# A change to a kernel

A Trainium2 kernel in Tile for eight cores. Each change is traced through the code before it is run; then its result is given, and at the end why.

## The inputs

From the reference program:

~~~python
D_MODEL = 1024
BATCH = 1
SEQ = 1024
DEPTH = 1
MEM_LEN = 256
FOX_HEAD_DIM = 64
FOX_WIDTH = D_MODEL // 2
FOX_HEADS = FOX_WIDTH // FOX_HEAD_DIM
HGRN_KDIM = 128
HGRN_VDIM = 128
HGRN_WIDTH = D_MODEL - FOX_WIDTH
HGRN_HEADS = HGRN_WIDTH // HGRN_VDIM
IN_COLS = 3 * FOX_WIDTH + FOX_HEADS + 4 * HGRN_WIDTH
XATTN_HEADS = 4
XATTN_HEAD_DIM = D_MODEL // XATTN_HEADS
D_FF = 2816
CONV_WIDTH = 3
Q_BLOCK = 128
HGRN_CHUNK = 64
LN_EPS = 1e-5
RMS_EPS = 1e-6
ALPHA = (2.0 * DEPTH) ** 0.25
BETA = (8.0 * DEPTH) ** -0.25
kernel_name = 'hymba_fox_hgrn2_convffn_deepnorm'
_drawn_inputs = setup_float32
def setup_float32(seed: int = 0) -> dict:
    key = jax.random.key(0)
    ks = jax.random.split(key, 24)
    f32 = jnp.float32
    nrm = lambda k, shp, s: jax.random.normal(k, shp, f32) * s
    d_is = D_MODEL ** -0.5
    col_scale = jnp.concatenate([
        jnp.ones((2 * FOX_WIDTH,), f32), jnp.full((FOX_WIDTH,), BETA, f32),
        jnp.ones((FOX_HEADS + 2 * HGRN_WIDTH,), f32), jnp.full((HGRN_WIDTH,), BETA, f32),
        jnp.ones((HGRN_WIDTH,), f32)])
    kv_scale = jnp.concatenate([jnp.ones((D_MODEL,), f32), jnp.full((D_MODEL,), BETA, f32)])
    return {
        'x': nrm(ks[0], (BATCH, SEQ, D_MODEL), 1.0),
        'mem': nrm(ks[1], (BATCH, MEM_LEN, D_MODEL), 1.0),
        'w_in': nrm(ks[2], (DEPTH, D_MODEL, IN_COLS), d_is) * col_scale,
        'b_fox_f': jax.random.uniform(ks[3], (DEPTH, FOX_HEADS), f32, 1.0, 4.0),
        'hgrn_lb_logits': nrm(ks[4], (DEPTH + 1, HGRN_WIDTH), 0.5),
        'hgrn_norm_g': 1.0 + nrm(ks[5], (DEPTH, HGRN_WIDTH), 0.02),
        'w_out': nrm(ks[6], (DEPTH, D_MODEL, D_MODEL), d_is * BETA),
        'ln1_g': 1.0 + nrm(ks[7], (DEPTH, D_MODEL), 0.02),
        'ln1_b': nrm(ks[8], (DEPTH, D_MODEL), 0.02),
        'xa_wq': nrm(ks[9], (DEPTH, D_MODEL, D_MODEL), d_is),
        'xa_wkv': nrm(ks[10], (DEPTH, D_MODEL, 2 * D_MODEL), d_is) * kv_scale,
        'xa_wo': nrm(ks[11], (DEPTH, D_MODEL, D_MODEL), d_is * BETA),
        'ln2_g': 1.0 + nrm(ks[12], (DEPTH, D_MODEL), 0.02),
        'ln2_b': nrm(ks[13], (DEPTH, D_MODEL), 0.02),
        'ffn_w_up': nrm(ks[14], (DEPTH, D_MODEL, 2 * D_FF), d_is),
        'ffn_conv_w': nrm(ks[15], (DEPTH, CONV_WIDTH, 2 * D_FF), CONV_WIDTH ** -0.5),
        'ffn_conv_b': nrm(ks[16], (DEPTH, 2 * D_FF), 0.02),
        'ffn_w_down': nrm(ks[17], (DEPTH, D_FF, D_MODEL), D_FF ** -0.5 * BETA),
        'ln3_g': 1.0 + nrm(ks[18], (DEPTH, D_MODEL), 0.02),
        'ln3_b': nrm(ks[19], (DEPTH, D_MODEL), 0.02),
    }
def setup_float32(seed=0):
    import zlib
    import numpy as np
    out = dict(_drawn_inputs(seed))
    spreads = {}
    factors = {'hgrn_norm_g': 21.463,
     'ln1_g': 2.74,
     'ln1_b': 2.898,
     'ln2_g': 2.772,
     'ffn_conv_b': 6.77,
     'ln3_g': 8.447,
     'ln3_b': 8.259,
     'ln2_b': 6.306}
    for name, (base, spread) in spreads.items():
        noise = np.random.default_rng([zlib.crc32(name.encode()), seed]).standard_normal(out[name].shape)
        drawn = base * np.exp(spread * noise) if base else spread * noise
        out[name] = __import__('jax').numpy.asarray(drawn.astype(out[name].dtype))
    for name, factor in factors.items():
        out[name] = (out[name] * factor).astype(out[name].dtype)
    return out
def setup_inputs():
    return {k: jnp.asarray(v).astype(jnp.bfloat16) for k, v in setup_float32(0).items()}
~~~

## The kernel

This version passes the check below. Parts that the changes do not touch are left out, as marked.

~~~python
import math
import ml_dtypes
import numpy as np
from concourse import bass, mybir
from concourse.replica_groups import PhysicalAddress, get_dma_mask_from_physical, logical_to_physical_core_id
F = mybir.dt.float32
B = mybir.dt.bfloat16
U16 = mybir.dt.uint16
ACT = mybir.ActivationFunctionType
ALU = mybir.AluOpType
AX = mybir.AxisListType
ALPHA = 2.0 ** 0.25
NEG = -1.0e30
GROUPS = [list(range(8))]
NT = 130
DEPTH = 4
LAG = 8
def input_shard_spec():
    return {}
def _consts():
    i = np.arange(128)
    ident = np.eye(128)
# ... lines 23 to 25 left out
    cb = np.concatenate([ident, cm_qk, cm_qk.T, ident * a_hi, ident * a_lo], axis=1)
# ... lines 27 to 37 left out
def kernel(tc, ins, outs):
# ... lines 39 to 52 left out
    tp = nc.tensor.partition_id()
    V, S, G, T = nc.vector, nc.scalar, nc.gpsimd, nc.tensor
    ET = mybir.EngineType
# ... lines 56 to 58 left out
    def load(out_ap, in_ap):
        d = nc.sync.dma_start(out=out_ap, in_=in_ap)
        if len(bulk) >= DEPTH:
            tc.add_manual_dep(getattr(d, "ins", d), getattr(bulk[-DEPTH], "ins", bulk[-DEPTH]).name, sync_dep, reason="pace loads")
        bulk.append(d)
        return d
    with (
        tc.sbuf_pool(name="pers", bufs=1) as P,
        tc.psum_pool(name="psum", bufs=1) as PS,
        tc.manual_schedule(engines=eng),
    ):
        turn = {}
        def ring(tag, n):
            i = turn.get(tag, 0)
            turn[tag] = i + 1
            return f"{tag}_{i % n}"
        def b1(shape, dtype=F, name="b1"):
            return PS.tile(shape, dtype, name=name, tag=ring("b1", 4), bufs=1)
        def s2(shape, dtype=F, name="s2"):
            return PS.tile(shape, dtype, name=name, tag=ring("s2", 2), bufs=1)
        def warm(n):
            wt = b1([128, 512], name="wt")
            for _ in range(n):
                T.matmul(wt[:], lhsT=ident, rhs=wsrc[:], start=True, stop=True)
        S.preload_act_table_set("sigmoid_and_others")
        cb = P.tile([128, 640], B, name="cb")
        cf = P.tile([128, 272], F, name="cf")
        cu = P.tile([128, 4, 128], U16, name="cu")
        xT = P.tile([128, 8, 1026], B, name="xT", tag="xT")
        kvR = P.tile([128, 8, 512], B, name="kvR")
        sinR = P.tile([128, 8, 128], B, name="sinR", tag="sinR")
        foxR = P.tile([64, 8, NT], B, name="foxR")
        hgR = P.tile([128, 8, NT], B, name="hgR")
        prh = P.tile([128, 3], F, name="prh")
        prm = P.tile([128, 32], F, name="prm")
        cvw = P.tile([128, 4, 44], F, name="cvw")
        onesN = P.tile([128, 128], B, name="onesN")
        onesV = P.tile([128, 128], B, name="onesV")
        eps6 = P.tile([128, 1], F, name="eps6")
        eps5 = P.tile([128, 1], F, name="eps5")
        qz = P.tile([128, 72], B, name="qz")
        xraw = P.tile([128, 8, 1024], B, name="xraw", tag="wup0")
        ident = cb[:, 0:128]
        cm_qk, cm_kq = cb[:, 128:256], cb[:, 256:384]
        aI_hi, aI_lo = cb[:, 384:512], cb[:, 512:640]
        tri_f, ones_f = cf[:, 0:128], cf[:, 128:256]
        wm = {}
        def wmat(name):
            wm[name] = P.tile([128, 8, 1024], B, name=name, tag="wm", bufs=3)
            return wm[name]
        A_cm = tc.sbuf_pool(name="stA", bufs=1, side="left")
        A = A_cm.__enter__()
        A1_cm = tc.sbuf_pool(name="stA1", bufs=1, side="right")
        A1 = A1_cm.__enter__()
        whg = A1.tile([128, 4, 8, 128], B, name="whg")
        wqk = A1.tile([128, 8, 128], B, name="wqk")
        wvf = A1.tile([128, 8, 65], B, name="wvf")
        wkv = A1.tile([128, 8, 256], B, name="wkv")
        memr = A1.tile([128, 2, 1024], B, name="memr")
        bfx = A.tile([128, 1], B, name="bfx")
        pinA = A.tile([3, 128], B, name="pinA")
        pinB = A.tile([32, 128], B, name="pinB")
        cwr = A.tile([44, 4, 128], B, name="cwr")
        def ldx(t):
            nc.sync.dma_start(out=xraw[:, t, :], in_=x_d[t * 128:(t + 1) * 128, :])
        def ldhg(s):
            nc.sync.dma_start(out=whg[:, s], in_=win[:, :, bass.ds(1544 + s * 512 + sph * 128, 128)])
# ... lines 126 to 144 left out
        nc.sync.dma_start(out=cu[:].rearrange("p a b -> p (a b)"), in_=cu_d[:, :])
        for n, src in (("w_out", "w_out"), ("wq", "xa_wq"), ("wo", "xa_wo")):
            w = wmat(n)
            wd = ins[src][0].rearrange("(k p) n -> p k n", p=128)
            for k in range(8):
                load(w[:, k, :], wd[:, k, :])
            if n == "w_out":
                for i, m in enumerate(("ln1_g", "ln1_b", "ln2_g", "ln2_b")):
                    nc.sync.dma_start(out=pinB[i * 8:(i + 1) * 8, :], in_=ins[m][0].rearrange("(k p) -> k p", p=128))
                nc.sync.dma_start(out=cwr[:, 0:3, :], in_=ins["ffn_conv_w"][0].rearrange("c (j p) -> j c p", p=128))
                nc.sync.dma_start(out=cwr[:, 3, :], in_=ins["ffn_conv_b"][0].rearrange("(j p) -> j p", p=128))
        def ldup(w, c0, n, dep=None, ks=range(8)):
            for k in ks:
                d = load(w[:, k, :, 0:n * 128], wup_d[:, k, :, c0 * 128:(c0 + n) * 128])
                if dep is not None and k == ks[0]:
                    tc.add_manual_dep(getattr(d, "ins", d), getattr(dep, "ins", dep).name, sync_dep, reason="exchange first")
        wsrc = P.tile([128, 512], B, name="wsrc")
        G.memset(wsrc[:], 0.0)
        G.memset(xT[:, :, 0:2], 0.0)
        rst = A.tile([128, 512], F, name="rst")
        G.memset(rst[:], 1.0)
        G.memset(rst[:].rearrange("p (c l) -> p c l", l=128)[:, :, 0:1], 0.0)
        qa = A.tile([128, 1024], B, name="qa")
        ka = A.tile([128, 1024], B, name="ka")
# ... lines 169 to 172 left out
        va = A.tile([128, 8, 128], B, name="va")
# ... lines 174 to 179 left out
        qe = A.tile([128, 4, 512], B, name="qe")
        ke = A.tile([128, 4, 512], B, name="ke")
        G.memset(qe[:], 0.0)
        G.memset(ke[:], 0.0)
        foxS = A.tile([64, 8, NT], B, name="foxS")
# ... lines 185 to 194 left out
        wup = [P.tile([128, 8, 2, 512], B, name="wup0", tag="wup0")]
# ... lines 196 to 198 left out
        pp = s2([128, 3], B, name="pp")
        T.transpose(pp[:], pinA[:], ident[0:3, 0:3])
        V.tensor_copy(prh[:], pp[:])
        dlb = A.tile([128, 1], F, name="dlb")
        oml = A.tile([128, 1], F, name="oml")
# ... lines 204 to 208 left out
        sg = A.tile([128, 512], F, name="sg", tag="fa")
        S.activation(sg[:], zp[:], ACT.Sigmoid, scale=-1.0)
        kk = A.tile([128, 512], F, name="kk", tag="kk")
        V.tensor_scalar(kk[:], sg[:], oml[:], None, op0=ALU.mult)
        kkb = A.tile([128, 512], B, name="kkb")
# ... lines 214 to 217 left out
        sgg = A.tile([128, 512], F, name="sgg", tag="fb")
        S.activation(sgg[:], gp[:], ACT.Sigmoid)
        S.preload_act_table_set("natural_log_exp_and_others")
        logf = A.tile([128, 512], F, name="logf", tag="fc")
        S.activation(logf[:], kk[:], ACT.Ln, bias=1.0, scale=-1.0)
        gate = A.tile([128, 512], B, name="gate")
        V.scalar_tensor_tensor(gate[:], gp[:], prh[:, 2:3], sgg[:], op0=ALU.mult, op1=ALU.mult)
        xf = A.tile([128, 8], F, name="xf")
# ... lines 226 to 233 left out
        ab = A.tile([128, 8], F, name="ab")
        V.scalar_tensor_tensor(ab[:], xf[:], -1.0, xf[:], op0=ALU.mult, op1=ALU.max)
        e8 = A.tile([128, 8], F, name="e8")
        S.activation(e8[:], ab[:], ACT.Exp, scale=-1.0)
        l8 = A.tile([128, 8], F, name="l8")
        S.activation(l8[:], e8[:], ACT.Ln, bias=1.0)
        cum = A.tile([128, 512], F, name="cum")
        V.tensor_tensor_scan(cum[:], rst[:], logf[:], 0.0, op0=ALU.mult, op1=ALU.add)
        lf = A.tile([128, 8], F, name="lf")
        V.scalar_tensor_tensor(lf[:], xf[:], 0.0, l8[:], op0=ALU.min, op1=ALU.subtract)
        lfi = A.tile([128, 8], F, name="lfi")
        V.tensor_tensor_scan(lfi[:], ones_f[:, 0:8], lf[:], 0.0, op0=ALU.mult, op1=ALU.add)
        lfx = A.tile([128, 8], F, name="lfx")
        V.tensor_tensor(lfx[:], lfi[:], lf[:], op=ALU.subtract)
        flg = P.tile([128, 2], F, name="flg")
        V.tensor_copy(flg[:, 0:1], cf[:, bass.ds(256 + vp, 1)])
        V.tensor_copy(flg[:, 1:2], cf[:, bass.ds(264 + vp, 1)])
        ev = A.tile([128, 6, 512], F, name="ev")
        ee = A.tile([128, 8, 512], B, name="ee")
        dl = A.tile([128, 4], F, name="dl")
        c4 = cum[:].rearrange("p (c l) -> p c l", l=128)
        def level(li, h, E1):
            cv = cum[:].rearrange("p (n s h) -> p n s h", s=2, h=h)
            dv = ev[:, li, :].rearrange("p (n s h) -> p n s h", s=2, h=h)
            nb = 512 // (2 * h)
            bnd = cv[:, :, 0, h - 1:h].to_broadcast([128, nb, h])
            E1.tensor_tensor(dv[:, :, 0, :], bnd, cv[:, :, 0, :], op=ALU.subtract)
            E1.tensor_tensor(dv[:, :, 1, :], cv[:, :, 1, :], bnd, op=ALU.subtract)
# ... lines 262 to 265 left out
        for hh in range(2):
# ... lines 267 to 270 left out
            if hh == 0:
# ... lines 272 to 274 left out
                nsp = A.tile([128, 3, 8], B, name="nsp")
                nc_ = A.tile([128, 8], F, name="nc_")
                V.tensor_scalar(nc_[:], pcs[:], -1.0, None, op0=ALU.mult)
                V.tensor_copy(nsp[:, 0, :], nc_[:])
                r1 = A.tile([128, 8], F, name="r1")
# ... lines 280 to 293 left out
        mx = A.tile([128, 8], F, name="mx")
        msp = A.tile([128, 2, 8], B, name="msp")
        def rowmax(i):
            n = (i + 1) * 128
            sc = s2([128, 1024], name="sc")
            for c0 in range(0, n, 512):
                c1 = min(n, c0 + 512)
                T.matmul(sc[:, c0:c1], lhsT=qa[0:67, i * 128:n], rhs=ka[0:67, c0:c1], start=True, stop=c1 != n)
            T.matmul(sc[:, n - 128:n], lhsT=ident, rhs=cm_qk, start=False, stop=True)
            V.tensor_reduce(mx[:, i:i + 1], sc[:, 0:n], axis=AX.X, op=ALU.max, negate=True)
        def maxrow(g):
            q4 = slice(g * 4, g * 4 + 4)
            V.tensor_copy(msp[:, 0, q4], mx[:, q4])
            V.tensor_tensor(msp[:, 1, q4], mx[:, q4], msp[:, 0, q4], op=ALU.subtract)
        def maxrow_t(g):
            pr = b1([2, 512], name="pr2")
            for j in range(4):
                T.matmul(pr[:, j * 128:(j + 1) * 128], lhsT=msp[:, :, g * 4 + j], rhs=ident, start=True, stop=True)
            S.copy(qa[96:98, g * 512:(g + 1) * 512], pr[:])
        pTs = {}
        foxdone = []
        def score(qh, kt):
            q0 = qh * 512
            pT = A.tile([128, 512], B, name="pT", tag="pT", bufs=12)
            pTs[qh, kt] = pT
            lo = max(q0, kt * 128)
            w = q0 + 512 - lo
            ps = b1([128, 512], name="ps")
            diag = kt * 128 >= q0
            T.matmul(ps[:, 0:w], lhsT=ka[0:98, kt * 128:(kt + 1) * 128], rhs=qa[0:98, lo:lo + w], start=True, stop=not diag)
            if diag:
                T.matmul(ps[:, 0:128], lhsT=ident, rhs=cm_kq, start=False, stop=True)
            S.activation(pT[:, lo - q0:512], ps[:, 0:w], ACT.Exp)
        pfs = {}
        def pvmul(qh, k0, k1):
            q0 = qh * 512
            nk = 4 * (qh + 1)
            if k0 == 0:
                pfs[qh] = s2([128, 512], name="pf")
            pf = pfs[qh]
            for kt in range(k0, k1):
                lo = max(q0, kt * 128)
                T.matmul(pf[:, lo - q0:512], lhsT=va[:, kt, :], rhs=pTs[qh, kt][:, lo - q0:512], start=(kt == 0), stop=(kt == nk - 1))
        def pvnorm(qh):
            pf = pfs[qh]
            rc = A.tile([64, 512], F, name="rc", tag="fa" if qh == 0 else "fc")
            S.activation(rc[:], pf[64:128, :], ACT.Ln)
            S.activation(rc[:], rc[:], ACT.Exp, scale=-1.0)
            return rc
        def foxout(qh, rc):
            pf = pfs[qh]
            rv = rc[:].rearrange("p (a b) -> p a b", b=128)
            pfv = pf[0:64, :].rearrange("p (a b) -> p a b", b=128)
            V.tensor_tensor(foxS[:, qh * 4:qh * 4 + 4, 2:NT], pfv, rv, op=ALU.mult)
            nx = 4 if qh == 0 else 3
            fd = V.tensor_tensor(foxS[:, qh * 4 + 1:qh * 4 + 1 + nx, 0:2], pfv[:, 0:nx, 126:128], rv[:, 0:nx, 126:128], op=ALU.mult)
            foxdone.append(fd)
        def v4(a, s, h):
            return a.rearrange("p (n s h) -> p n s h", s=2, h=h)[:, :, s, :]
        qb = A.tile([128, 512], B, name="qb")
        kb = A.tile([128, 512], B, name="kb")
        qd = A.tile([128, 512], B, name="qd")
        def kmul(li, h):
            G.tensor_tensor(v4(ke[:, li, :], 0, h), v4(kkb[:], 0, h), v4(ee[:, li, :], 0, h), op=ALU.mult)
        def qmul(li, h):
            G.tensor_tensor(v4(qe[:, li, :], 1, h), v4(hq[:], 1, h), v4(ee[:, li, :], 1, h), op=ALU.mult)
        cc_cm = tc.collective(replica_groups=GROUPS, shared_outs=[kvR[:], sinR[:], foxR[:], hgR[:]], sems=4)
        cc = cc_cm.__enter__()
        phq = b1([128, 512], name="phq")
        def qhproj(k0, k1):
            for k in range(k0, k1):
                T.matmul(phq[:], lhsT=whg[:, 0, k, :], rhs=xT[:, k, bass.ds(th, 512)], start=(k == 0), stop=(k == 7))
        phv = b1([128, 4, 128], name="phv")
        def vproj(i):
            for k in range(8):
                T.matmul(phv[:, i, :], lhsT=xT[:, k, bass.ds(th + i * 128, 128)], rhs=whg[:, 2, k, :], start=(k == 0), stop=(k == 7))
        def dexp(li):
            S.activation(ee[:, li, :], ev[:, li, :], ACT.Exp)
# ... lines 372 to 377 left out
        hq = A.tile([128, 512], B, name="hq")
# ... lines 379 to 386 left out
        kd = A.tile([128, 512], B, name="kd", tag="kd")
# ... lines 388 to 396 left out
        kdT = A.tile([128, 4, 128], B, name="kdT")
# ... lines 398 to 402 left out
        hv = A.tile([128, 4, 128], B, name="hv")
        S.copy(hv[:], phv[:])
        dexp(3)
        kmul(3, 8)
        qmul(3, 8)
        S.activation(ee[:, 6, :], cum[:], ACT.Exp)
        G.tensor_tensor(qd[:], hq[:], ee[:, 6, :], op=ALU.mult)
        dp = A.tile([128, 4], F, name="dp")
        V.tensor_tensor_scan(dp[:], dl[:], rst[:, 0:1].to_broadcast([128, 4]), 1.0, op0=ALU.mult, op1=ALU.add)
        dpf = A.tile([128, 4, 1], F, name="dpf")
        V.tensor_copy(dpf[:, 0:1, 0], flg[:, 1:2])
        V.tensor_scalar(dpf[:, 1:4, 0], dp[:, 0:3], flg[:, 1:2], None, op0=ALU.mult)
        qdp = A.tile([128, 512], B, name="qdp")
        G.tensor_tensor(qdp[:].rearrange("p (c l) -> p c l", l=128), qd[:].rearrange("p (c l) -> p c l", l=128), dpf[:].to_broadcast([128, 4, 128]), op=ALU.mult)
        rowmax(5)
        maxrow_t(0)
        memT = A1.tile([128, 8, 256], B, name="memT")
        ptms = {}
        def memtr(m):
            ptm = b1([128, 8, 128], B, name="ptm")
            for k in range(8):
                T.transpose(ptm[:, k, :], memr[:, m, k * 128:(k + 1) * 128], ident)
            ptms[m] = ptm
        def memcopy(m):
            V.tensor_copy(memT[:, :, m * 128:(m + 1) * 128], ptms[m][:])
        rowmax(6)
        for kt in range(2):
            score(0, kt)
        S.activation(ee[:, 4, :], ev[:, 4, :], ACT.Exp)
        rowmax(7)
        for kt in range(2, 4):
# ... lines 434 to 436 left out
        pu = b1([128, 4, 128], name="pu")
# ... lines 438 to 440 left out
        st = A.tile([128, 4, 128], F, name="st")
# ... lines 442 to 444 left out
        sout = A.tile([128, 128], B, name="sout")
        V.tensor_copy(sout[:], st[:, 3, :])
        i_s = cc.remote_dma_broadcast_einops(sinR[:], sout[:], remote_sem=cc.sems[1], repeat="R p f -> S p R f")
        stb = A.tile([128, 3, 128], B, name="stb")
# ... lines 449 to 455 left out
        sT = A.tile([128, 4, 128], B, name="sT")
# ... lines 457 to 467 left out
        def hscore(li, lh, rh):
            pl = b1([128, 4, 128], name="pl")
            for c in range(4):
                cs = slice(c * 128, (c + 1) * 128)
                T.matmul(pl[:, c, :], lhsT=lh[:, cs], rhs=rh[:, cs], start=True, stop=True)
            V.copy_predicated(sT[:], cu[:, li - 1:li, :].to_broadcast([128, 4, 128]), pl[:])
        foxout(0, rc0)
        score(1, 0)
# ... lines 476 to 482 left out
        memtr(1)
        memcopy(1)
        score(1, 5)
        po = s2([128, 512], name="po")
        T.matmul(po[:], lhsT=wsrc[0:1, 0:128], rhs=wsrc[0:1, :], start=True, stop=False)
        for c in range(4):
            cs = slice(c * 128, (c + 1) * 128)
            T.matmul(po[:, cs], lhsT=hv[:, c, :], rhs=sT[:, c, :], start=False, stop=False)
            if c:
                T.matmul(po[:, cs], lhsT=stb[:, c - 1, :], rhs=qd[:, cs], start=False, stop=False)
        pvmul(1, 2, 5)
        score(1, 6)
        score(1, 7)
        cc.wait_inc(cc.sems[1], i_s, acquire=[sinR[:]])
        T.matmul(po[:], lhsT=sinR[:, bass.ds((tp // 2) * 2, 1), :].rearrange("p a f -> p (a f)"), rhs=qdp[:], start=False, stop=True)
        sq = A.tile([128, 512], B, name="sq", tag="kd")
        S.activation(sq[:], po[:], ACT.Square)
        tg = A.tile([128, 512], F, name="tg", tag="kk")
        V.tensor_tensor(tg[:], po[:], gate[:], op=ALU.mult)
        pvmul(1, 5, 7)
        pss = b1([128, 512], name="pss")
        T.matmul(pss[:], lhsT=onesV[:], rhs=sq[:], start=True, stop=True)
        lr = A.tile([128, 512], F, name="lr", tag="fb")
        S.activation(lr[:], pss[:], ACT.Ln, bias=eps6[:])
        S.activation(lr[:], lr[:], ACT.Exp, scale=-0.5)
        pvmul(1, 7, 8)
        rc1 = pvnorm(1)
        hgS = A.tile([128, 8, NT], B, name="hgS")
        V.tensor_tensor(hgS[:, 0:4, 2:NT], tg[:].rearrange("p (a b) -> p a b", b=128), lr[:].rearrange("p (a b) -> p a b", b=128), op=ALU.mult)
        V.tensor_copy(hgS[:, 4:8, 2:NT], hgS[:, 0:4, 2:NT])
        h5 = hgS[:].rearrange("p (a b) f -> p a b f", a=2)
        G.tensor_copy(h5[:, :, 1:4, 0:2], h5[:, 0:1, 0:3, 128:130].to_broadcast([128, 2, 3, 2]))
        G.tensor_copy(h5[:, :, 0:1, 0:2], h5[:, 0:1, 3:4, 128:130].to_broadcast([128, 2, 1, 2]))
        foxout(1, rc1)
        i_h = cc.remote_dma_broadcast_einops(hgR[:], hgS[:], remote_sem=cc.sems[3], rearrange="R p S f -> S p R f")
        i_f = cc.remote_dma_broadcast_einops(foxR[:], foxS[:], remote_sem=cc.sems[2], rearrange="R p S f -> S p R f")
        pp = b1([128, 32], B, name="pp2")
        T.transpose(pp[:], pinB[:], ident[0:32, 0:32])
        pc = b1([128, 4, 44], B, name="pc")
        for c in range(4):
            T.transpose(pc[:, c, :], cwr[:, c, :], ident[0:44, 0:44])
        S.copy(prm[:], pp[:])
        S.copy(cvw[:], pc[:])
        kvs = P.tile([128, 2, 512], B, name="kvs", tag="sinR")
        pkv = b1([128, 512], name="pkv")
        for k in range(8):
            T.matmul(pkv[:, 0:256], lhsT=wkv[:, k, 0:128], rhs=memT[:, k, :], start=(k == 0), stop=(k == 7))
        for m in range(2):
            for k in range(8):
                T.matmul(pkv[:, 256 + m * 128:384 + m * 128], lhsT=memT[:, k, m * 128:(m + 1) * 128], rhs=wkv[:, k, 128:256], start=(k == 0), stop=(k == 7))
        S.copy(kvs[:, 0, :], pkv[:])
        i_kv = cc.remote_dma_broadcast_einops(kvR[:], kvs[:, 0, :], remote_sem=cc.sems[0], repeat="R p f -> S p R f")
        A1_cm.__exit__(None, None, None)
        E_cm = tc.sbuf_pool(name="stE", bufs=1, side="right", reuse_waits="tile")
        E = E_cm.__enter__()
        cc.wait_inc(cc.sems[3], i_h, acquire=[hgR[:]])
        cc.wait_inc(cc.sems[2], i_f, acquire=[foxR[:]])
        A_cm.__exit__(None, None, None)
        with tc.sbuf_pool(name="stF", bufs=1, side="left", reuse_waits="tile") as R:
            ldup(wup[0], 0, 4, foxdone[-1], range(4, 8))
            for c0 in (4, 10, 16):
                w = (E if c0 == 10 else R).tile([128, 8, 2, 768], B, name=f"wup{c0}")
                wup.append(w)
                ldup(w, c0, 6)
            wdn = []
# ... lines 548 to 552 left out
            g3 = E.tile([128, 1024], B, name="g3")
            b3 = E.tile([128, 1024], B, name="b3")
            nc.sync.dma_start(out=g3[:], in_=ins["ln3_g"][0:1, :].to_broadcast([128, 1024]))
            nc.sync.dma_start(out=b3[:], in_=ins["ln3_b"][0:1, :].to_broadcast([128, 1024]))
            xo = R.tile([128, 8, NT], B, name="xo", tag="xo")
            V.tensor_copy(xo[:], xT[:, :, bass.ds(vp * 128, NT)])
            mixT = R.tile([128, 8, NT], B, name="mixT", tag="mx")
            mixF, mixH = mixT[:, 0:4, :], mixT[:, 4:8, :]
            fv2 = foxR[:].rearrange("p (h s) t -> p h s t", s=2)
            S.copy(mixF[0:64], fv2[:, :, 0, :])
            V.tensor_copy(mixF[64:128], fv2[:, :, 1, :])
            hv2 = hgR[:].rearrange("p (h s) t -> p h s t", s=2)
            V.tensor_copy(mixH[:, :, 2:NT], hv2[:, :, bass.ds(vp // 4, 1), 2:NT].rearrange("p h s t -> p (h s) t"))
            V.tensor_copy(mixH[:, :, 0:2], hv2[:, :, bass.ds(((vp + 7) % 8) // 4, 1), 0:2].rearrange("p h s t -> p (h s) t"))
            mix = [mixT[:, j, :] for j in range(8)]
            BK = ((0, 3), (3, 6), (6, 7), (7, 8))
            def ln_t(w, rhs, resid, gcol, bcol, name, flag=None):
                pre = R.tile([128, 8, 2, NT], B, name="pre", tag="pre")
                res = R.tile([128, 8, NT], B, name=name)
                pst = s2([128, 2, NT], name="pst")
                def stats(lo, hi):
                    for k in range(lo, hi):
                        T.matmul(pst[:], lhsT=onesN[:], rhs=pre[:, k], start=(k == 0), stop=(k == 7))
                for gi, (lo, hi) in enumerate(BK):
                    py = b1([128, 3, NT], name="py")
                    for n in range(lo, hi):
                        for k in range(8):
                            T.matmul(py[:, n - lo, :], lhsT=w[:, k, n * 128:(n + 1) * 128], rhs=rhs[k], start=(k == 0), stop=(k == 7))
                    V.scalar_tensor_tensor(pre[:, lo:hi, 0, :], resid[:, lo:hi, :], ALPHA, py[:, 0:hi - lo, :], op0=ALU.mult, op1=ALU.add)
                    S.activation(pre[:, lo:hi, 1, :], pre[:, lo:hi, 0, :], ACT.Square)
                    if gi:
                        stats(*BK[gi - 1])
                stats(*BK[-1])
                warm(10)
                msq = R.tile([128, NT], F, name="msq", tag="msq")
                S.activation(msq[:], pst[:, 0, :], ACT.Square)
                mb = R.tile([128, 1, NT], B, name="mb", tag="mb")
                S.copy(mb[:, 0, :], pst[:, 0, :])
                var = R.tile([128, NT], F, name="var", tag="var")
                V.tensor_tensor(var[:], pst[:, 1, :], msq[:], op=ALU.subtract)
                rs = R.tile([128, 1, NT], B, name="rs", tag="rs")
                S.activation(var[:], var[:], ACT.Ln, bias=eps5[:])
                S.activation(rs[:, 0, :], var[:], ACT.Exp, scale=-0.5)
                p0 = pre[:, :, 0, :]
                t1 = R.tile([128, 8, NT], B, name="t1", tag="t1")
                V.tensor_tensor(t1[:], p0, mb[:].to_broadcast([128, 8, NT]), op=ALU.subtract)
                def aff(j, e):
                    g, b = prm[:, gcol + j:gcol + j + 1], prm[:, bcol + j:bcol + j + 1]
                    if e is S:
                        S.activation(res[:, j, h0:], t1[:, j, h0:], ACT.Identity, scale=g, bias=b)
                    else:
                        e.tensor_scalar(res[:, j, h0:], t1[:, j, h0:], g, b, op0=ALU.mult, op1=ALU.add)
                h0 = 0 if flag is None else 2
                for h4 in range(2):
                    c = slice(h4 * 4, h4 * 4 + 4)
                    V.tensor_tensor(t1[:, c], t1[:, c], rs[:].to_broadcast([128, 4, NT]), op=ALU.mult)
                if flag is not None:
                    G.tensor_tensor(res[:, :, 0:2], t1[:, :, 0:2], flag[:, 0, :].to_broadcast([128, 8, 2]), op=ALU.mult)
                for j, e in ((0, S), (1, G), (4, V), (2, S), (5, V), (3, G), (6, V), (7, V)):
                    aff(j, e)
                if flag is not None:
                    G.tensor_tensor(res[:, :, 0:2], res[:, :, 0:2], flag[:, 1, :].to_broadcast([128, 8, 2]), op=ALU.add)
                return res
            gbh = R.tile([128, 2, 8, 1], F, name="gbh")
            V.tensor_scalar(gbh[:].rearrange("p a b c -> p (a b c)"), prm[:, 16:32], flg[:, 0:1], None, op0=ALU.mult)
            x1 = ln_t(wm["w_out"], mix, xo, 0, 8, "x1")
            qT = R.tile([128, 8, NT], B, name="qT", tag="xo")
            lgs = [b1([128, 2, 256], name=f"lg{a}") for a in range(2)]
            def qproj(lo, hi):
                py = s2([128, 4, 256], name="pyq")
                for n in range(lo, hi):
                    for k in range(8):
                        T.matmul(py[:, n - lo, 0:NT], lhsT=wm["wq"][:, k, n * 128:(n + 1) * 128], rhs=x1[:, k, :], start=(k == 0), stop=(k == 7))
                (V.tensor_copy if lo == 6 else S.copy)(qT[:, lo:hi, :], py[:, 0:hi - lo, 0:NT])
            def logits(h):
                for j in range(2):
                    T.matmul(lgs[h // 2][:, h % 2, :], lhsT=qT[:, 2 * h + j, 2:NT], rhs=kvR[:, 2 * h + j, 0:256], start=(j == 0), stop=(j == 1))
            nm = R.tile([128, 4], F, name="nm")
            pe = R.tile([128, 4, 256], B, name="pe")
            sm = R.tile([128, 4], F, name="sm")
            nz = R.tile([8, 1], F, name="nz")
            pez = R.tile([8, 256], B, name="pez")
            sz = R.tile([8, 1], F, name="sz")
            pTx = R.tile([128, 8, NT], B, name="pTx")
            def smax(a):
                hs = slice(2 * a, 2 * a + 2)
                V.tensor_reduce(nm[:, hs], lgs[a][:], axis=AX.X, op=ALU.max, negate=True)
                V.tensor_scalar(nm[:, hs], nm[:, hs], 1.0 / 16.0, None, op0=ALU.mult)
                for h in (2 * a, 2 * a + 1):
                    S.activation(pe[:, h, :], lgs[a][:, h % 2, :], ACT.Exp, bias=nm[:, h:h + 1], scale=1.0 / 16.0, accum_out=sm[:, h:h + 1])
            def snorm(a):
                hs = slice(2 * a, 2 * a + 2)
                V.reciprocal(sm[:, hs], sm[:, hs])
                for h in (2 * a, 2 * a + 1):
                    V.tensor_scalar(pe[:, h, :], pe[:, h, :], sm[:, h:h + 1], None, op0=ALU.mult)
            def ptrans(a, e):
                ptx = b1([128, 4, 128], B, name="ptx")
                for h in range(2):
                    for j in range(2):
                        T.transpose(ptx[:, 2 * h + j, :], pe[:, 2 * a + h, j * 128:(j + 1) * 128], ident)
                (S.copy if e is S else V.tensor_copy)(pTx[:, 4 * a:4 * a + 4, 2:NT], ptx[:])
            cc.wait_inc(cc.sems[0], i_kv, acquire=[kvR[:]])
            cc_cm.__exit__(None, None, None)
            qproj(0, 4)
            qproj(4, 6)
            logits(0)
            logits(1)
            smax(0)
            qproj(6, 8)
            logits(2)
            logits(3)
            qzv = qz[:].rearrange("p (h r) -> p h r", r=18)[:, :, 0:16].rearrange("p h (j t) -> p h j t", t=8)[:, :, :, 0:2]
            S.copy(qzv, qT[:, :, 0:2].rearrange("p (h j) t -> p h j t", j=2))
            lz = b1([8, 256], name="lz")
            for n in range(8):
                T.matmul(lz[:], lhsT=qz[:, n * 8:n * 8 + 8], rhs=kvR[:, n, 0:256], start=(n == 0), stop=(n == 7))
            smax(1)
            snorm(0)
            V.tensor_reduce(nz[:], lz[:], axis=AX.X, op=ALU.max, negate=True)
            V.tensor_scalar(nz[:], nz[:], 1.0 / 16.0, None, op0=ALU.mult)
            S.activation(pez[:], lz[:], ACT.Exp, bias=nz[:], scale=1.0 / 16.0, accum_out=sz[:])
            ptrans(0, S)
            snorm(1)
            V.reciprocal(sz[:], sz[:])
            V.tensor_scalar(pez[:], pez[:], sz[:], None, op0=ALU.mult)
            ptrans(1, V)
            ptz = b1([128, 2, 8], B, name="ptz")
            for j in range(2):
                T.transpose(ptz[:, j, :], pez[:, j * 128:(j + 1) * 128], ident[0:8, 0:8])
            V.tensor_copy(pTx[:].rearrange("p (h j) t -> p j h t", j=2)[:, :, :, 0:2], ptz[:].rearrange("p j (h t) -> p j h t", t=2))
            oT = R.tile([128, 8, NT], B, name="oT", tag="mx")
# ... lines 684 to 691 left out
            hT = R.tile([128, 22, 128], B, name="hT")
# ... lines 693 to 696 left out
            def down(ci, hs=(0, 1)):
                for hh in hs:
                    T.matmul(pds[hh][:], lhsT=hT[:, ci, :], rhs=wdn[ci][:, hh * 512:hh * 512 + 512], start=False, stop=(ci == 21))
            def gact(ci, cvo):
                sl = R.tile([128, 128], B, name="sl", tag=ring("sl", 2), bufs=1)
                S.activation(sl[:], cvo[1][:], ACT.Silu)
                G.tensor_tensor(hT[:, ci, :], cvo[0][:], sl[:], op=ALU.mult)
            prev = None
            for ci, (w, i) in enumerate(ups):
                pu = b1([128, 2, NT], name="pup")
                for s in range(2):
                    for k in range(8):
                        T.matmul(pu[:, s, :], lhsT=w[:, k, s, i * 128:(i + 1) * 128], rhs=x2[:, k, :], start=(k == 0), stop=(k == 7))
                if ci == 0:
                    for hh in range(2):
                        for j in range(4):
                            c = slice(j * 128, (j + 1) * 128)
                            T.matmul(pds[hh][:, c], lhsT=x2[:, hh * 4 + j, 2:NT], rhs=aI_hi, start=(j == 0), stop=False)
                            T.matmul(pds[hh][:, c], lhsT=x2[:, hh * 4 + j, 2:NT], rhs=aI_lo, start=False, stop=False)
                if ci >= LAG:
                    down(ci - LAG)
                cvo, tas = [], []
                for s in range(2):
                    ch = s * 22 + ci
                    ta = R.tile([128, 128], F, name="ta", tag=ring("ta", 4), bufs=1)
                    S.activation(ta[:], pu[:, s, 0:128], ACT.Identity, scale=cvw[:, 0, ch:ch + 1], bias=cvw[:, 3, ch:ch + 1])
                    tas.append(ta)
                for s in range(2):
                    ch = s * 22 + ci
                    ta = tas[s]
                    tb = R.tile([128, 128], F, name="tb", tag=ring("tb", 4), bufs=1)
                    tcv = R.tile([128, 128], B, name="tcv", tag=ring("tcv", 4), bufs=1)
                    V.scalar_tensor_tensor(tb[:], pu[:, s, 1:129], cvw[:, 1, ch:ch + 1], ta[:], op0=ALU.mult, op1=ALU.add)
                    V.scalar_tensor_tensor(tcv[:], pu[:, s, 2:130], cvw[:, 2, ch:ch + 1], tb[:], op0=ALU.mult, op1=ALU.add)
                    cvo.append(tcv)
                if ci:
                    gact(ci - 1, prev)
# ... lines 734 to 743 left out
            bs = R.tile([128, 2, 6], F, name="bs")
            for hh in range(2):
                V.bn_stats(bs[:, hh, :], pds[hh][:])
            mv = R.tile([128, 2], F, name="mv")
            V.bn_aggr(mv[:], bs[:])
            rs3 = R.tile([128, 1], F, name="rs3")
            S.activation(rs3[:], mv[:, 1:2], ACT.Ln, bias=eps5[:])
            S.activation(rs3[:], rs3[:], ACT.Exp, scale=-0.5)
            y1 = R.tile([128, 1024], F, name="y1", tag="pre")
            yo = R.tile([128, 1024], B, name="yo", tag="t1")
            every = P.tile([128, 8, 1024], B, name="every", tag="xT")
# ... lines 755 to 758 left out
            with tc.collective(replica_groups=GROUPS, shared_outs=[every[:]], sems=2) as cc:
                for arm in tc.SwitchCoreId([ET.Pool]):
# ... lines 761 to 771 left out
                    if me == 0:
                        cc.wait_entry_barrier(synchronizes=[])
                        for hh in range(2):
                            cc.wait_inc(cc.sems[hh], total, acquire=[every[:, 1:8, hh * 512:hh * 512 + 512]])
            ov = out[0].rearrange("(r p) n -> p r n", p=128)
            with tc.If(sp == 0):
# ... lines 778 to 783 left out
~~~

## The check

Each version is built for the chip and then run in the instruction-level simulator with its race detector on. The run must end, and the outputs must be finite and agree with the reference within bounds. A version can fail by a data race, a semaphore race, a deadlock, NaN or inf, wrong values, a read of memory that it has not written, or a refusal by the build. The simulator fills memory that was never written with NaN and refuses most reads of bytes that still belong to an earlier tile. Tile gives a tile its slot at its first write; tiles of one tag take their slots in the order in which the code first writes them, while other ready work may be reordered; a deadlock over slots is found when the kernel is built.

## Change 1, to the kernel above

~~~diff
--- before.py
+++ after.py
@@ -79,16 +79,16 @@
         def warm(n):
             wt = b1([128, 512], name="wt")
             for _ in range(n):
-                T.matmul(wt[:], lhsT=ident, rhs=wsrc[:], start=True, stop=True)
+                T.matmul(wt[:], lhsT=ident, rhs=cb[:, 0:512], start=True, stop=True)
         S.preload_act_table_set("sigmoid_and_others")
         cb = P.tile([128, 640], B, name="cb")
         cf = P.tile([128, 272], F, name="cf")
         cu = P.tile([128, 4, 128], U16, name="cu")
         xT = P.tile([128, 8, 1026], B, name="xT", tag="xT")
-        kvR = P.tile([128, 8, 512], B, name="kvR")
+        kvR = P.tile([128, 8, 640], B, name="kvR")
         sinR = P.tile([128, 8, 128], B, name="sinR", tag="sinR")
         foxR = P.tile([64, 8, NT], B, name="foxR")
-        hgR = P.tile([128, 8, NT], B, name="hgR")
+        hgR = P.tile([128, 8, NT], B, name="hgR", tag="hgR")
         prh = P.tile([128, 3], F, name="prh")
         prm = P.tile([128, 32], F, name="prm")
         cvw = P.tile([128, 4, 44], F, name="cvw")
@@ -158,7 +158,7 @@
                 d = load(w[:, k, :, 0:n * 128], wup_d[:, k, :, c0 * 128:(c0 + n) * 128])
                 if dep is not None and k == ks[0]:
                     tc.add_manual_dep(getattr(d, "ins", d), getattr(dep, "ins", dep).name, sync_dep, reason="exchange first")
-        wsrc = P.tile([128, 512], B, name="wsrc")
+        wsrc = A.tile([128, 512], B, name="wsrc")
         G.memset(wsrc[:], 0.0)
         G.memset(xT[:, :, 0:2], 0.0)
         rst = A.tile([128, 512], F, name="rst")
@@ -483,6 +483,11 @@
         memtr(1)
         memcopy(1)
         score(1, 5)
+        pp = b1([128, 32], B, name="pp2")
+        T.transpose(pp[:], pinB[:], ident[0:32, 0:32])
+        pc = b1([128, 4, 44], B, name="pc")
+        for c in range(4):
+            T.transpose(pc[:, c, :], cwr[:, c, :], ident[0:44, 0:44])
         po = s2([128, 512], name="po")
         T.matmul(po[:], lhsT=wsrc[0:1, 0:128], rhs=wsrc[0:1, :], start=True, stop=False)
         for c in range(4):
@@ -491,6 +496,12 @@
             if c:
                 T.matmul(po[:, cs], lhsT=stb[:, c - 1, :], rhs=qd[:, cs], start=False, stop=False)
         pvmul(1, 2, 5)
+        S.copy(prm[:], pp[:])
+        S.copy(cvw[:], pc[:])
+        gbl = A1.tile([128, 8, 33], B, name="gbl")
+        G.memset(gbl[:], 0.0)
+        G.tensor_scalar(gbl[:, :, 0], prm[:, 0:8], -1.0, None, op0=ALU.mult)
+        G.tensor_copy(gbl[:, :, 32], prm[:, 8:16])
         score(1, 6)
         score(1, 7)
         cc.wait_inc(cc.sems[1], i_s, acquire=[sinR[:]])
@@ -516,25 +527,24 @@
         foxout(1, rc1)
         i_h = cc.remote_dma_broadcast_einops(hgR[:], hgS[:], remote_sem=cc.sems[3], rearrange="R p S f -> S p R f")
         i_f = cc.remote_dma_broadcast_einops(foxR[:], foxS[:], remote_sem=cc.sems[2], rearrange="R p S f -> S p R f")
-        pp = b1([128, 32], B, name="pp2")
-        T.transpose(pp[:], pinB[:], ident[0:32, 0:32])
-        pc = b1([128, 4, 44], B, name="pc")
-        for c in range(4):
-            T.transpose(pc[:, c, :], cwr[:, c, :], ident[0:44, 0:44])
-        S.copy(prm[:], pp[:])
-        S.copy(cvw[:], pc[:])
-        kvs = P.tile([128, 2, 512], B, name="kvs", tag="sinR")
+        kvs = P.tile([128, 1024], B, name="kvs", tag="sinR")
+        G.memset(kvs[:, 512:640], 0.0)
+        pcg = b1([33, 128], name="pcg")
+        for k in range(8):
+            T.matmul(pcg[:], lhsT=gbl[:, k, :], rhs=wm["wq"][:, k, bass.ds(tp * 128, 128)], start=(k == 0), stop=(k == 7))
         pkv = b1([128, 512], name="pkv")
         for k in range(8):
             T.matmul(pkv[:, 0:256], lhsT=wkv[:, k, 0:128], rhs=memT[:, k, :], start=(k == 0), stop=(k == 7))
         for m in range(2):
             for k in range(8):
                 T.matmul(pkv[:, 256 + m * 128:384 + m * 128], lhsT=memT[:, k, m * 128:(m + 1) * 128], rhs=wkv[:, k, 128:256], start=(k == 0), stop=(k == 7))
-        S.copy(kvs[:, 0, :], pkv[:])
-        i_kv = cc.remote_dma_broadcast_einops(kvR[:], kvs[:, 0, :], remote_sem=cc.sems[0], repeat="R p f -> S p R f")
+        S.copy(kvs[0:33, 512:640], pcg[:])
+        S.copy(kvs[:, 0:512], pkv[:])
+        i_kv = cc.remote_dma_broadcast_einops(kvR[:], kvs[:, 0:640], remote_sem=cc.sems[0], repeat="R p f -> S p R f")
         A1_cm.__exit__(None, None, None)
         E_cm = tc.sbuf_pool(name="stE", bufs=1, side="right", reuse_waits="tile")
         E = E_cm.__enter__()
+        warm(6)
         cc.wait_inc(cc.sems[3], i_h, acquire=[hgR[:]])
         cc.wait_inc(cc.sems[2], i_f, acquire=[foxR[:]])
         A_cm.__exit__(None, None, None)
@@ -566,10 +576,15 @@
             V.tensor_copy(mixH[:, :, 0:2], hv2[:, :, bass.ds(((vp + 7) % 8) // 4, 1), 0:2].rearrange("p h s t -> p (h s) t"))
             mix = [mixT[:, j, :] for j in range(8)]
             BK = ((0, 3), (3, 6), (6, 7), (7, 8))
-            def ln_t(w, rhs, resid, gcol, bcol, name, flag=None):
+            rr = R.tile([64, NT], B, name="rr")
+            def ln_t(w, rhs, resid, gcol, bcol, name, flag=None, early=None):
                 pre = R.tile([128, 8, 2, NT], B, name="pre", tag="pre")
                 res = R.tile([128, 8, NT], B, name=name)
                 pst = s2([128, 2, NT], name="pst")
+                pg = None if early is None else P.tile([128, 8, NT], B, name="pg", tag="hgR")
+                p0 = pre[:, :, 0, :]
+                def gain(j):
+                    return prm[:, gcol + j:gcol + j + 1]
                 def stats(lo, hi):
                     for k in range(lo, hi):
                         T.matmul(pst[:], lhsT=onesN[:], rhs=pre[:, k], start=(k == 0), stop=(k == 7))
@@ -580,24 +595,38 @@
                             T.matmul(py[:, n - lo, :], lhsT=w[:, k, n * 128:(n + 1) * 128], rhs=rhs[k], start=(k == 0), stop=(k == 7))
                     V.scalar_tensor_tensor(pre[:, lo:hi, 0, :], resid[:, lo:hi, :], ALPHA, py[:, 0:hi - lo, :], op0=ALU.mult, op1=ALU.add)
                     S.activation(pre[:, lo:hi, 1, :], pre[:, lo:hi, 0, :], ACT.Square)
+                    if early is not None:
+                        for j in range(lo, hi):
+                            V.tensor_scalar(pg[:, j, :], p0[:, j, :], gain(j), None, op0=ALU.mult)
                     if gi:
                         stats(*BK[gi - 1])
+                if early is not None:
+                    early[0](pg, 0, 7)
                 stats(*BK[-1])
-                warm(10)
-                msq = R.tile([128, NT], F, name="msq", tag="msq")
+                if early is not None:
+                    early[0](pg, 7, 8)
+                else:
+                    warm(10)
+                msq = R.tile([128, NT], F, name="msq", tag="ta_0")
                 S.activation(msq[:], pst[:, 0, :], ACT.Square)
                 mb = R.tile([128, 1, NT], B, name="mb", tag="mb")
                 S.copy(mb[:, 0, :], pst[:, 0, :])
-                var = R.tile([128, NT], F, name="var", tag="var")
+                var = R.tile([128, NT], F, name="var", tag="ta_1")
                 V.tensor_tensor(var[:], pst[:, 1, :], msq[:], op=ALU.subtract)
-                rs = R.tile([128, 1, NT], B, name="rs", tag="rs")
+                rs = R.tile([128, 1, NT], F, name="rs", tag="rs")
+                if early is not None:
+                    V.tensor_copy(rr[0:32, :], mb[0:32, 0, :])
                 S.activation(var[:], var[:], ACT.Ln, bias=eps5[:])
+                if early is not None:
+                    S.activation(rr[32:64, :], var[32:64, :], ACT.Exp, scale=0.5)
                 S.activation(rs[:, 0, :], var[:], ACT.Exp, scale=-0.5)
-                p0 = pre[:, :, 0, :]
+                if early is not None:
+                    early[1](pg, rs)
                 t1 = R.tile([128, 8, NT], B, name="t1", tag="t1")
-                V.tensor_tensor(t1[:], p0, mb[:].to_broadcast([128, 8, NT]), op=ALU.subtract)
+                E1 = V if early is None else G
+                E1.tensor_tensor(t1[:], p0, mb[:].to_broadcast([128, 8, NT]), op=ALU.subtract)
                 def aff(j, e):
-                    g, b = prm[:, gcol + j:gcol + j + 1], prm[:, bcol + j:bcol + j + 1]
+                    g, b = gain(j), prm[:, bcol + j:bcol + j + 1]
                     if e is S:
                         S.activation(res[:, j, h0:], t1[:, j, h0:], ACT.Identity, scale=g, bias=b)
                     else:
@@ -605,25 +634,50 @@
                 h0 = 0 if flag is None else 2
                 for h4 in range(2):
                     c = slice(h4 * 4, h4 * 4 + 4)
-                    V.tensor_tensor(t1[:, c], t1[:, c], rs[:].to_broadcast([128, 4, NT]), op=ALU.mult)
+                    E1.tensor_tensor(t1[:, c], t1[:, c], rs[:].to_broadcast([128, 4, NT]), op=ALU.mult)
                 if flag is not None:
                     G.tensor_tensor(res[:, :, 0:2], t1[:, :, 0:2], flag[:, 0, :].to_broadcast([128, 8, 2]), op=ALU.mult)
                 for j, e in ((0, S), (1, G), (4, V), (2, S), (5, V), (3, G), (6, V), (7, V)):
-                    aff(j, e)
+                    aff(j, e if early is None else G)
                 if flag is not None:
                     G.tensor_tensor(res[:, :, 0:2], res[:, :, 0:2], flag[:, 1, :].to_broadcast([128, 8, 2]), op=ALU.add)
                 return res
             gbh = R.tile([128, 2, 8, 1], F, name="gbh")
             V.tensor_scalar(gbh[:].rearrange("p a b c -> p (a b c)"), prm[:, 16:32], flg[:, 0:1], None, op0=ALU.mult)
-            x1 = ln_t(wm["w_out"], mix, xo, 0, 8, "x1")
+            def qmm(py, pg, n, k0, k1):
+                for k in range(k0, k1):
+                    T.matmul(py, lhsT=wm["wq"][:, k, n * 128:(n + 1) * 128], rhs=pg[:, k, :], start=(k == 0), stop=False)
+            def qclose(py, n):
+                T.matmul(py, lhsT=kvR[0:33, n, 512:640], rhs=rr[0:33, :], start=False, stop=True)
+            pqs = []
+            def q_first(pg, k0, k1):
+                if k0 == 0:
+                    pqs.append(b1([128, NT], name="pq0"))
+                    qmm(pqs[0][:], pg, 0, 0, k1)
+                    return
+                qmm(pqs[0][:], pg, 0, k0, 8)
+                for n in range(1, 4):
+                    pqs.append(b1([128, NT], name=f"pq{n}"))
+                    qmm(pqs[n][:], pg, n, 0, 8)
+            def q_rest(pg, rs):
+                cc.wait_inc(cc.sems[0], i_kv, acquire=[kvR[:]])
+                for n in range(4):
+                    qclose(pqs[n][:], n)
+                    V.tensor_tensor(qT[:, n, :], pqs[n][:], rs[:, 0, :], op=ALU.mult)
+                for lo in (4, 6):
+                    py = s2([128, 2, 256], name="pyq")
+                    for n in (lo, lo + 1):
+                        qmm(py[:, n - lo, 0:NT], pg, n, 0, 8)
+                        qclose(py[:, n - lo, 0:NT], n)
+                    V.tensor_tensor(qT[:, lo:lo + 2, :], py[:, :, 0:NT], rs[:].to_broadcast([128, 2, NT]), op=ALU.mult)
+                    if lo == 4:
+                        lgs.extend(b1([128, 2, 256], name=f"lg{a}") for a in range(2))
+                        logits(0)
+                        logits(1)
+                        smax(0)
+                logits(2)
+                logits(3)
             qT = R.tile([128, 8, NT], B, name="qT", tag="xo")
-            lgs = [b1([128, 2, 256], name=f"lg{a}") for a in range(2)]
-            def qproj(lo, hi):
-                py = s2([128, 4, 256], name="pyq")
-                for n in range(lo, hi):
-                    for k in range(8):
-                        T.matmul(py[:, n - lo, 0:NT], lhsT=wm["wq"][:, k, n * 128:(n + 1) * 128], rhs=x1[:, k, :], start=(k == 0), stop=(k == 7))
-                (V.tensor_copy if lo == 6 else S.copy)(qT[:, lo:hi, :], py[:, 0:hi - lo, 0:NT])
             def logits(h):
                 for j in range(2):
                     T.matmul(lgs[h // 2][:, h % 2, :], lhsT=qT[:, 2 * h + j, 2:NT], rhs=kvR[:, 2 * h + j, 0:256], start=(j == 0), stop=(j == 1))
@@ -651,16 +705,9 @@
                     for j in range(2):
                         T.transpose(ptx[:, 2 * h + j, :], pe[:, 2 * a + h, j * 128:(j + 1) * 128], ident)
                 (S.copy if e is S else V.tensor_copy)(pTx[:, 4 * a:4 * a + 4, 2:NT], ptx[:])
-            cc.wait_inc(cc.sems[0], i_kv, acquire=[kvR[:]])
+            lgs = []
+            x1 = ln_t(wm["w_out"], mix, xo, 0, 8, "x1", early=(q_first, q_rest))
             cc_cm.__exit__(None, None, None)
-            qproj(0, 4)
-            qproj(4, 6)
-            logits(0)
-            logits(1)
-            smax(0)
-            qproj(6, 8)
-            logits(2)
-            logits(3)
             qzv = qz[:].rearrange("p (h r) -> p h r", r=18)[:, :, 0:16].rearrange("p h (j t) -> p h j t", t=8)[:, :, :, 0:2]
             S.copy(qzv, qT[:, :, 0:2].rearrange("p (h j) t -> p h j t", j=2))
             lz = b1([8, 256], name="lz")
@@ -718,15 +765,15 @@
                 cvo, tas = [], []
                 for s in range(2):
                     ch = s * 22 + ci
-                    ta = R.tile([128, 128], F, name="ta", tag=ring("ta", 4), bufs=1)
-                    S.activation(ta[:], pu[:, s, 0:128], ACT.Identity, scale=cvw[:, 0, ch:ch + 1], bias=cvw[:, 3, ch:ch + 1])
+                    ta = R.tile([128, NT], F, name="ta", tag=ring("ta", 4), bufs=1)
+                    S.activation(ta[:, 0:128], pu[:, s, 0:128], ACT.Identity, scale=cvw[:, 0, ch:ch + 1], bias=cvw[:, 3, ch:ch + 1])
                     tas.append(ta)
                 for s in range(2):
                     ch = s * 22 + ci
                     ta = tas[s]
-                    tb = R.tile([128, 128], F, name="tb", tag=ring("tb", 4), bufs=1)
+                    tb = R.tile([128, 128], F, name="tb", tag=ring("tb", 2), bufs=1)
                     tcv = R.tile([128, 128], B, name="tcv", tag=ring("tcv", 4), bufs=1)
-                    V.scalar_tensor_tensor(tb[:], pu[:, s, 1:129], cvw[:, 1, ch:ch + 1], ta[:], op0=ALU.mult, op1=ALU.add)
+                    V.scalar_tensor_tensor(tb[:], pu[:, s, 1:129], cvw[:, 1, ch:ch + 1], ta[:, 0:128], op0=ALU.mult, op1=ALU.add)
                     V.scalar_tensor_tensor(tcv[:], pu[:, s, 2:130], cvw[:, 2, ch:ch + 1], tb[:], op0=ALU.mult, op1=ALU.add)
                     cvo.append(tcv)
                 if ci:
~~~

### Trace

1. The hunks, in order.
- `warm`: rhs becomes `cb[:, 0:512]`.
- `kvR` grows to `[128, 8, 640]`, and `hgR` gets tag "hgR".
- `wsrc` moves from pool P to A.
- `pp2` and `pc` (ring b1) and their copies to `prm` and `cvw` move ahead of `score(1, 6)`. `gbl` `[128, 8, 33]` is new in A1, written on G.
- `kvs` becomes `[128, 1024]`. `pcg` `[33, 128]` is new (b1), the broadcast is 640 wide, and `warm(6)` is added.
- `ln_t` gains `early`, `pg` (tag "hgR"), `rr`, an fp32 `rs`, and `msq`/`var` on tags ta_0/ta_1. LN1's affine work goes to G.
- `q_first`/`q_rest` replace `qproj`, and the wait on sems[0] moves inside `ln_t`.
- `ta` is NT wide, and the `tb` ring shrinks from 4 to 2.

2. Algebra. LN1 gives x1 = (p-m)·g·rs + b. Hence x1·W = rs·(Σ p·g·W − m·gW + bW/rs). `gbl[:, :, 0]` holds −g and `gbl[:, :, 32]` holds b, because `pinB` rows 0:8 are ln1_g and 8:16 are ln1_b. `pcg` row 0 is then −gW, rows 1..31 are zero and row 32 is bW, for columns `tp * 128`. `rr` rows 0:32 hold the mean. Row 32 holds Exp(0.5·Ln(var+eps)), which is 1/rs. Rows 1..31 multiply zeros. The last product by `rs` restores the formula.

3. Are all 33 rows written? `G.memset(gbl[:], 0.0)` precedes both column writes. `G.memset(kvs[:, 512:640], 0.0)` covers all partitions, then `S.copy(kvs[0:33, 512:640], pcg[:])` and `S.copy(kvs[:, 0:512], pkv[:])` finish the 640 sent columns. `rr[0:32]` comes from V and `rr[32:64]` from S. The matmul reads `rr[0:33]` and `kvR[0:33, n, 512:640]`: K = 33 on both sides, both bf16, both starting at partition 0. Starts 0 and 32 are quadrant starts. Nothing unwritten is read.

4. Is slot n of `kvR` the right column block? The broadcast `R p f -> S p R f` puts rank R in slot R, and the sender computes columns `tp * 128`. For n = 0, 3, 7 the receiver pairs slot n with `wq` columns n·128, the indexing that `logits` uses for K. The rhs shape (128 columns) matches `pcg`.

5. Ring b1, four banks. From the moved code the order is ptm(1), score(1,5), pp2, pc, score(1,6), score(1,7), pss, pcg, pkv, wt.
- score(1,6) takes ptm's bank, read by `memcopy(1)`. score(1,7) takes score(1,5)'s, read by its Exp.
- pss takes pp2's and pcg takes pc's. Both copies are written ahead of `score(1, 6)`, so no reader lies behind the new writer.
- pkv and wt take the banks of scores 6 and 7, whose Exps come first.

In LN1 four `py` tiles are followed by pq0..pq3, one per bank. Each `py` is consumed by its `V.scalar_tensor_tensor` inside the loop. After that, lg0 and lg1 take pq0's and pq1's banks, read by `V.tensor_tensor(qT[:, n, :], ...)`. lz and ptx follow in pq2 and pq3. No cycle appears.

6. Ring s2: pst, pyq(4), pyq(6). The second pyq falls on pst's slot, whose reads (`msq`, `mb`, `var`) precede `early[1]`. A pyq is 2·256·4 = 2048 bytes, one bank.

7. Accumulation groups. pq0 opens at k = 0, pauses after k = 6 while `stats(*BK[-1])` runs into pst, resumes at k = 7 and closes in `qclose`. Each pq has its own bank. In pyq, does the start of n = 5 clear n = 4? The Trainium skill's PSUM page says a first matmul clears the bits of the bank, not data, and n = 4 is already closed by `qclose`. It is unharmed. The logits pattern is likewise sequential.

8. `pg` on the slot of `hgR`, a shared_out. Can a late remote write land on `pg`? `cc.wait_inc(cc.sems[3], i_h, acquire=[hgR[:]])` collects the incoming writes. The two `mixH` copies on V read `hgR`, and the first `pg` write is a later V instruction. Sizes match: 2080 bytes both. Closed by that wait and those reads.

9. `kvs` on sinR's slot: G's memset must follow the po matmul that reads `sinR`. That matmul follows the sems[1] wait, and Tile orders the slot reuse.

10. Deadlock across cores. The kv send now needs `wq`, `gbl` and `prm`. `pinB`, `cwr` and `wq` loads precede the `ldup` loads that depend on `foxdone`, so none needs an exchange. Every core sends i_kv before its own sems[0] wait. That wait precedes the `qclose` reads of `kvR`.

11. `wsrc` in A: its printed readers are the po matmul only, before `A_cm.__exit__`. `warm` no longer touches it and can run later. `cb` is 640 wide, so 0:512 is in bounds. Its mask entries are built in `_consts`, partly left out; nothing reads `wt`.

12. Names. `q_rest` uses `qT`, `lgs`, `logits`, `smax`, `nm`, `pe`, `sm`, all assigned before `ln_t` is called. The second call of `ln_t` is left out; the new argument has a default, so positional order is kept. `p0` is defined before the loop that uses it.

13. Engines. New G operands (`p0`, `mb`, `rs`, `t1`, `res`, `prm`, `gbl`, `kvs`) are all in SBUF. V's `qT` products take one PSUM input and one SBUF input. `rs` in fp32 against bf16 `t1` only raises precision.

14. `ta_0`/`ta_1`: msq and var of both norms come before the up loop's `ta` on S, at 130 fp32 each. With a `tb` ring of 2, each `tb` is read by the very next V instruction.

15. Space. Late phase, changes per partition: kvR +2048, wsrc −1024, rr +260, rs +260, msq/var −1040, ta +32, tb −1024, which gives −488 bytes. Early phase: kvR +2048, wsrc unchanged in sum (P to A), gbl +528, which gives +2576. Printed tiles there come to about 103.3 KB for P, 81 KB for A and 24.1 KB for A1: some 208.5 KB against about 212,800 bytes. The exact total is not formed here. `E` is entered while A is open, but its printed tiles come after `A_cm.__exit__`. Whether the pool reserves its 28,672 bytes on entry is not shown; if so, the margin would be about nil. This stays a residual risk.

16. Numerics. The mean and std rows are rounded to bf16, as are gW and bW. The mean was already bf16 before, and b is about 0.06, so rounding stays at the level of the other bf16 products.

17. Weighing. No certain fault was found. The riskiest new access is `pg` over `hgR`, closed by the sems[3] wait and the V reads of `mixH`. The remaining doubt is SBUF space in the early phase, then precision. The forecast is a pass.

Verdict before the run: it passes the check (chance of passing: 77 in 100).

### Result

The version was refused by the build.

~~~text
ValueError: Not enough space for pool "stE" with 28 kb per partition, max_allocated=0 in MemoryType.SB. There was 27.6875 kb per partition left
Pool allocated at kernel.py:627
~~~

## Trying a fix

Step 15 named this doubt: "stE" needs 28 kb (28,672 bytes) beside P and A; 27.6875 kb (28,352) remain, so 320 bytes are missing. The wider `kvR` added 2,048. `wsrc`, last read for `po`, can sit in A1, which exits before E: 1,024 bytes come free and the early sum stays.

~~~diff
--- before.py
+++ after.py
@@ -159,5 +159,5 @@
                 if dep is not None and k == ks[0]:
                     tc.add_manual_dep(getattr(d, "ins", d), getattr(dep, "ins", dep).name, sync_dep, reason="exchange first")
-        wsrc = A.tile([128, 512], B, name="wsrc")
+        wsrc = A1.tile([128, 512], B, name="wsrc")
         G.memset(wsrc[:], 0.0)
         G.memset(xT[:, :, 0:2], 0.0)
~~~

The space at the entry of "stE" becomes 28.6875 kb, 704 bytes more than the pool takes. P, A and A1 together keep their sum, and that sum was already placed. The `po` matmul precedes `A1_cm.__exit__`, and tiles of E wait for A1's last uses. A left-out reader of `wsrc` is unlikely. The larger risk is a second fault in the rebuilt LN1 or query path, which the refusal hid, or the space of "stF". Chance of passing: 80 in 100.

The patched version passed the check.

The run confirms that 1,024 bytes fewer in `A` let "stE" fit, and no second fault appeared; it was not run on a chip. The patch cures the fault for the check and gives up nothing of the change, since `wsrc` still leaves P. The forecast's "A left-out reader of `wsrc` is unlikely" is a guess at left-out lines. Opening `E` below `A_cm.__exit__` is another possible place, untested.

## Why change 1 failed

The rule that decides the case is the message's own: a pool needs its whole size when it is opened, whenever its tiles are first written. Here `E_cm.__enter__()` stands ahead of `A_cm.__exit__`, so P and A both count in full. Before the change these lines had 30,400 bytes for the pool, 1,728 more than it takes. Moving `wsrc` from P to `A` gave nothing back at this point.

On a chip. The build refuses this version, so no program exists and nothing reaches a chip.

The trace in hindsight. Step 15 reached the right place and stopped short. It noted that `E` is entered while `A` is open and said that the margin would be "about nil" if the pool reserves its bytes on entry, yet step 17 forecast a pass. Its main sum, "some 208.5 KB" (the parts give 208,310 bytes), used A1's 24,096 bytes, although `E` takes 28,672 after A1 closes, so that was not the tightest moment. Its growth of +2576 counted `gbl`, which is gone by then; the relevant growth is 2,048.

With the pool counted whole on entry, a byte total would have settled it. The printed P tiles give 103,308 bytes and the printed A tiles 80,906; with 28,672 that is 212,886 of about 212,800. Padding each tile to 32 bytes per partition adds 116 in P and 150 in A, giving 213,152, which is over the limit by the 320 bytes that are missing in the message. The patched version takes 1,024 bytes out of `A` and so clears this moment.

To carry over. When a change enlarges a persistent tile, add up the bytes, padding included, at each point where a new pool is opened while an old one is still open. Moving a tile that has a slot of its own in both pools from one to the other frees nothing if both are open there; moving it to one already closed does.
